# A change to a kernel

A Trainium2 kernel in Tile. Each change is traced through the code before it is run; then its result is given, and at the end why.

## The inputs

From the reference program:

~~~python
D_MODEL = 1024
BATCH = 1
SEQ = 512
DEPTH = 2
N_MIXERS = 2
N_MLSTM_LAYERS = (DEPTH + 1) // 2
N_CONV_LAYERS = DEPTH // 2
M_HEADS = 4
M_DV = D_MODEL // M_HEADS
M_DQK = M_DV // 2
M_QK_WIDTH = 2 * M_HEADS * M_DQK
M_V_WIDTH = M_HEADS * M_DV
M_IN_WIDTH = M_QK_WIDTH + M_V_WIDTH + M_V_WIDTH + 2 * M_HEADS
M_CONV_K = 4
M_CHUNK = 64
FGATE_BIAS = 3.0
C_KERNEL = 31
D_FF = 2816
F_CONV_K = 3
EPS = 1e-6
kernel_name = "hybrid_mlstm_conformer_convffn"
_first_inputs = setup_inputs
_narrow_inputs = setup_inputs
~~~

The reference program's inputs, by name, type and shape:

~~~text
x: float32 [1, 512, 1024]
norm_mix: float32 [2, 1024]
norm_ffn: float32 [2, 1024]
norm_final: float32 [1024]
m_w_in: float32 [1, 1024, 3080]
m_conv_w: float32 [1, 4, 1024]
m_conv_b: float32 [1, 1024]
m_b_gates: float32 [1, 8]
m_head_norm: float32 [1, 1024]
m_w_out: float32 [1, 1024, 1024]
c_w_in: float32 [1, 1024, 2048]
c_b_in: float32 [1, 2048]
c_dw_w: float32 [1, 31, 1024]
c_dw_b: float32 [1, 1024]
c_ln_g: float32 [1, 1024]
c_ln_b: float32 [1, 1024]
c_w_out: float32 [1, 1024, 1024]
c_b_out: float32 [1, 1024]
f_w_up: float32 [2, 1024, 5632]
f_conv_w: float32 [2, 3, 5632]
f_conv_b: float32 [2, 5632]
f_w_down: float32 [2, 2816, 1024]
~~~

## The kernel

This version passes the check below.

~~~python
import numpy as np
from contextlib import ExitStack
import concourse.bass as bass
import concourse.tile as tile
from concourse import mybir
from concourse.masks import make_identity
from concourse._compat import with_exitstack
F32 = mybir.dt.float32
F32R = mybir.dt.float32r
AF = mybir.ActivationFunctionType
ALU = mybir.AluOpType
P = 128
T = 512
D = 1024
KD = D // P
FF = 2816
NF = FF // P
NH = 4
DV = 256
NTB = T // P
CK = 31
EPS = 1e-6
QSCALE = 128.0 ** -0.5
NEG = -1.0e30
NPH = 4
NTAU = T // NPH
NJ = (CK + 2 * NPH - 3) // NPH
GR = 68
_COLS = {}
_off = 0
for _n, _w in [("norm_mix", 16), ("norm_ffn", 16), ("norm_final", 8), ("mconv_w", 32),
               ("mconv_b", 8), ("head_norm", 8), ("c_b_in", 16), ("dw_w", 8 * CK),
               ("dw_b", 8), ("ln_g", 8), ("ln_b", 8), ("c_b_out", 8),
               ("fconv_w", 2 * 44 * 3), ("fconv_b", 88), ("b_gates", 1)]:
    _COLS[_n] = _off
    _off += _w
NPAR = _off
@with_exitstack
def hybrid_trunk(ctx, tc, x_in, par_in, tph_in, wg_in, wv_in, wqk_in, wo_in, mout_in, cin_in,
                 cout_in, up_in, down_in, out):
    nc = tc.nc
    V, A, G, PE = nc.vector, nc.scalar, nc.gpsimd, nc.tensor
    const = ctx.enter_context(tc.tile_pool(name="const", bufs=1))
    wraw = ctx.enter_context(tc.tile_pool(name="wraw", bufs=4))
    wsp = ctx.enter_context(tc.tile_pool(name="wsp", bufs=3))
    work = ctx.enter_context(tc.tile_pool(name="work", bufs=1))
    psum = ctx.enter_context(tc.tile_pool(name="psum", bufs=6, space=bass.MemoryType.PSUM))
    psms = ctx.enter_context(tc.tile_pool(name="psms", bufs=2, space=bass.MemoryType.PSUM))
    uid = [0]
    def nm(s):
        uid[0] += 1
        return f"{s}_{uid[0]}"
    def bank():
        return psum.tile([P, T], F32, tag="mm", name=nm("mm"))
    def small():
        return psms.tile([P, T], F32, tag="ms", name=nm("ms"))
    par = const.tile([P, NPAR], F32, name="par")
    nc.scalar.dma_start(out=par[:, :16], in_=par_in[:, :16])
    def pcol(name, i):
        o = _COLS[name] + i
        return par[:, o : o + 1]
    xall = const.tile([P, KD, T], F32, name="xall")
    xt = [xall[:, m, :] for m in range(KD)]
    ident = const.tile([P, P], F32, name="ident")
    make_identity(nc, ident)
    ones = const.tile([P, P], F32, name="ones")
    G.memset(ones, 1.0)
    invd = const.tile([P, P], F32, name="invd")
    G.memset(invd, 1.0 / D)
    onesr = const.tile([P, P], F32R, name="onesr")
    A.copy(onesr, ones)
    invdr = const.tile([P, P], F32R, name="invdr")
    A.copy(invdr, invd)
    mhalf = const.tile([P, 4], F32, name="mhalf")
    G.memset(mhalf, -0.5)
    seq = []
    for h in range(2):
        for u in range(4):
            seq.append((wv_in[h, u], 1024))
        if h == 0:
            seq.append((wg_in, KD * 36))
    for what in "q0 o0 o1 q1 o2 o3 q2 o4 q3 o5 o6 o7".split():
        i = int(what[1])
        if what[0] == "q":
            seq += [(wqk_in[i], 1024), (wqk_in[4 + i], 1024)]
        else:
            seq.append((wo_in[i], 1024))
    for m in range(8):
        seq.append((mout_in[m], 1024))
    def ffn_units(l):
        for j in range(NF):
            seq.append((up_in[l, j], 1024))
            seq.append((up_in[l, NF + j], 1024))
        for m in range(8):
            for k0, k1 in ((0, 8), (8, 16), (16, 22)):
                seq.append((down_in[l, m, :, k0 * P : k1 * P], (k1 - k0) * P))
    ffn_units(0)
    for j in range(8):
        seq += [(cin_in[j], 1024), (cin_in[8 + j], 1024)]
    for m in range(8):
        seq.append((cout_in[m], 1024))
    ffn_units(1)
    st = {"dma": 0, "split": 0, "get": 0}
    raws, splits = {}, {}
    def feed_to(ndma, nsplit):
        while st["dma"] < min(ndma, len(seq)):
            i = st["dma"]
            ap, n = seq[i]
            r = wraw.tile([P, 1024], F32, tag="wr", name=f"wr{i}")
            nc.sync.dma_start(out=r[:, :n], in_=ap)
            raws[i] = r
            st["dma"] += 1
        while st["split"] < min(nsplit, len(seq)):
            i = st["split"]
            n = seq[i][1]
            r = raws.pop(i)
            hi = wsp.tile([P, 1024], F32R, tag="wh", name=f"wh{i}")
            lo = wsp.tile([P, 1024], F32R, tag="wl", name=f"wl{i}")
            st["last"] = A.copy(hi[:, :n], r[:, :n])
            V.tensor_tensor(out=lo[:, :n], in0=r[:, :n], in1=hi[:, :n], op=ALU.subtract)
            splits[i] = (hi, lo)
            st["split"] += 1
    def next_unit():
        i = st["get"]
        feed_to(i + 4, i + 2)
        st["get"] += 1
        return splits.pop(i)
    def mm3(ps, lh, ll, rh, rl, start, stop):
        PE.matmul(ps, lh, rh, start=start, stop=False)
        PE.matmul(ps, lh, rl, start=False, stop=False)
        PE.matmul(ps, ll, rh, start=False, stop=stop)
    xh = [None] * KD
    xl = [None] * KD
    class Norm:
        acc = None
    def norm_split(m, g):
        x = xt[m]
        xh[m] = const.tile([P, T], F32R, tag=f"xh{m}", name=nm(f"xh{m}"))
        xl[m] = const.tile([P, T], F32R, tag=f"xl{m}", name=nm(f"xl{m}"))
        A.mul(xh[m], x, g)
        V.scalar_tensor_tensor(out=xl[m], in0=x, scalar=g, in1=xh[m].bitcast(F32),
                               op0=ALU.mult, op1=ALU.subtract)
    def norm_prep(nrm, m, g):
        norm_split(m, g)
        norm_sq(nrm, m, slice(0, T))
    def norm_sq(nrm, m, c):
        if m == 0 and c.start == 0:
            nrm.acc = work.tile([P, T], F32, tag="acc", name=nm("acc"))
        if m == 0:
            A.activation(nrm.acc[:, c], xt[m][:, c], AF.Square)
            return
        sq = work.tile([P, T], F32, tag="tmp", name=nm("sq"), bufs=4)
        A.activation(sq[:, c], xt[m][:, c], AF.Square)
        e = G if m < KD - 1 else V
        e.tensor_tensor(out=nrm.acc[:, c], in0=nrm.acc[:, c], in1=sq[:, c], op=ALU.add)
    def blocks(t, c):
        return t[:, c].rearrange("p (a b) -> p a b", b=P)
    def to_rows(src, c, tag):
        nb = (c.stop - c.start) // P
        dg = work.tile([P, T], F32, tag="tmp", name=nm("dg"), bufs=4)
        V.tensor_tensor(out=blocks(dg, c), in0=src,
                        in1=ident[:].unsqueeze(1).to_broadcast([P, nb, P]), op=ALU.mult)
        r4 = work.tile([P, NTB], F32, tag=tag, name=nm(tag))
        V.tensor_reduce(out=r4[:, :nb], in_=blocks(dg, c), op=ALU.add, axis=mybir.AxisListType.X)
        return r4
    def from_rows(r4, nb, pb):
        hl = work.tile([P, 2, NTB], F32R, tag="hl", name=nm("hl"))
        V.tensor_copy(hl[:, 0, :nb], r4[:, :nb])
        V.tensor_tensor(out=hl[:, 1, :nb], in0=r4[:, :nb], in1=hl[:, 0, :nb], op=ALU.subtract)
        for i in range(2):
            dg = work.tile([P, NTB, P], F32R, tag="tmp", name=nm("dgr"), bufs=4)
            v = V.tensor_tensor(out=dg[:, :nb], in0=ident[:].unsqueeze(1).to_broadcast([P, nb, P]),
                            in1=hl[:, i, :nb].bitcast(F32).unsqueeze(2).to_broadcast([P, nb, P]),
                            op=ALU.mult)
            PE.matmul(pb, onesr, dg[:, :nb].rearrange("p a b -> p (a b)"), start=i == 0, stop=i == 1)
        return v
    def col_mean(ps, t, c, w):
        h = work.tile([P, T], F32R, tag="tmp", name=nm("ch"), bufs=4)
        l = work.tile([P, T], F32R, tag="tmp", name=nm("cl"), bufs=4)
        A.copy(h[:, c], t[:, c])
        V.tensor_tensor(out=l[:, c], in0=t[:, c], in1=h[:, c], op=ALU.subtract)
        PE.matmul(ps, w, h[:, c], start=True, stop=False)
        PE.matmul(ps, w, l[:, c], start=False, stop=True)
    def rsqrt4(r4, nb, tag):
        o4 = work.tile([P, NTB], F32, tag=tag, name=nm(tag))
        G.tensor_tensor(out=o4[:, :nb], in0=r4[:, :nb], in1=mhalf[:, :nb], op=ALU.pow)
        return o4
    def row_sums(ps, ts, c, w):
        nb = (c.stop - c.start) // P
        for i, t in enumerate(ts):
            for b in range(nb):
                s = slice(c.start + b * P, c.start + (b + 1) * P)
                PE.matmul(ps[:, 2 * b : 2 * b + 2], t[:, s], w[:, :2], start=i + b == 0,
                          stop=i == len(ts) - 1 and b == nb - 1)
    def norm_rows(nrm, c):
        n = c.stop - c.start
        ps = small()
        col_mean(ps[:, :n], nrm.acc, c, invdr)
        r4 = to_rows(ps[:, :n].rearrange("p (a b) -> p a b", b=P), c, "ms4")
        V.tensor_scalar(out=r4[:, : n // P], in0=r4[:, : n // P], scalar1=EPS, scalar2=None,
                        op0=ALU.add)
        return rsqrt4(r4, n // P, "rs4")
    hooks = []
    def run_hook():
        if hooks:
            hooks.pop(0)()
    def norm_finish(nrm):
        def first():
            rs["mid"] = norm_rows(nrm, slice(0, T))
        def second():
            rs["r4"] = rs["mid"]
            pb = small()
            from_rows(rs["r4"], NTB, pb)
            rs["b"] = work.tile([P, T], F32, tag="rsb", name=nm("rsb"))
            A.copy(rs["b"], pb)
        hooks.extend([first, second])
    rs = {}
    nrm = Norm()
    first = wraw.tile([P, 1024], F32, tag="wr", name="wr0")
    for c in range(2):
        cs = slice(c * T, c * T + T)
        nc.sync.dma_start(out=first[:, cs], in_=seq[0][0][:, cs])
        nc.sync.dma_start(out=xt[c], in_=x_in[c])
    for m in range(2, KD):
        nc.sync.dma_start(out=xt[m], in_=x_in[m])
    hi = wsp.tile([P, 1024], F32R, tag="wh", name="wh0")
    lo = wsp.tile([P, 1024], F32R, tag="wl", name="wl0")
    for c in range(2):
        cs = slice(c * T, c * T + T)
        A.copy(hi[:, cs], first[:, cs])
        V.tensor_tensor(out=lo[:, cs], in0=first[:, cs], in1=hi[:, cs], op=ALU.subtract)
        norm_split(c, pcol("norm_mix", c))
    splits[0] = (hi, lo)
    st["dma"] = st["split"] = 1
    feed_to(2, 1)
    nc.scalar.dma_start(out=par[:, 16:], in_=par_in[:, 16:])
    for m in range(2, 4):
        norm_split(m, pcol("norm_mix", m))
    feed_to(4, 2)
    for m in range(4, KD):
        norm_split(m, pcol("norm_mix", m))
    feed_to(4, 3)
    with tc.issue_after(st["last"].ins):
        for m in range(KD):
            norm_sq(nrm, m, slice(0, T))
    norm_finish(nrm)
    mctx = ExitStack()
    mp = mctx.enter_context(tc.tile_pool(name="mlstm", bufs=1))
    fm = mp.tile([P, 5 * P], F32, name="fm")
    G.memset(fm, NEG)
    G.affine_select(out=fm[:, P : 2 * P], in_=fm[:, P : 2 * P], pattern=[[1, P]], base=0,
                    channel_multiplier=-1, compare_op=ALU.not_equal, fill=0.0)
    self_ = mp.tile([GR, 2 * NH, P], F32, tag="hn", name="self", bufs=2)
    G.memset(self_, 0.0)
    for b, base in ((0, -64), (NH, -32 + NH)):
        G.affine_select(out=self_[:, b : b + NH, :], in_=self_[:, b : b + NH, :],
                        pattern=[[1, NH], [0, P]], base=64 if b == 0 else 32,
                        channel_multiplier=-1, compare_op=ALU.not_equal, fill=1.0)
    sel = mp.tile([GR, 2 * NH, P], F32R, name="sel")
    A.copy(sel, self_)
    st4 = mp.tile([GR, T], F32, name="st4")
    G.memset(st4, 0.0)
    VW = DV + 2
    vh = [mp.tile([P, NTB, VW], F32R, tag=f"vgh{h}", name=f"vh{h}") for h in range(NH)]
    vl = [mp.tile([P, NTB, VW], F32R, tag=f"vgl{h}", name=f"vl{h}") for h in range(NH)]
    for h in range(NH):
        V.memset(vh[h][:, :, DV:VW].bitcast(F32), 1.0)
        V.memset(vl[h][:, :, DV:VW].bitcast(F32), 0.0)
    def v_pair(hp):
        pv = [bank() for _ in range(NTB)]
        for u in range(4):
            wh, wl = next_unit()
            for kk in range(2):
                k = 2 * u + kk
                c = slice(kk * T, (kk + 1) * T)
                for tb in range(NTB):
                    s = slice(tb * P, (tb + 1) * P)
                    mm3(pv[tb], xh[k][:, s], xl[k][:, s], wh[:, c], wl[:, c], k == 0, k == KD - 1)
                if k >= 6:
                    run_hook()
        return pv
    def v_store(hp, pv):
        for tb in range(NTB):
            for i in range(2):
                h = 2 * hp + i
                o = vh[h][:, tb, :DV]
                src = pv[tb][:, i * DV : (i + 1) * DV]
                A.mul(o, src, rs["r4"][:, tb : tb + 1])
                V.scalar_tensor_tensor(out=vl[h][:, tb, :DV], in0=src,
                                       scalar=rs["r4"][:, tb : tb + 1], in1=o.bitcast(F32),
                                       op0=ALU.mult, op1=ALU.subtract)
    pv = v_pair(0)
    wgh, wgl = next_unit()
    pg = small()
    for k in range(KD):
        c = slice(k * 36, (k + 1) * 36)
        mm3(pg[:36, :], wgh[:, c], wgl[:, c], xh[k], xl[k], k == 0, k == KD - 1)
    v_store(0, pv)
    V.tensor_tensor(out=pg[:36, :], in0=pg[:36, :], in1=rs["b"][:36, :], op=ALU.mult)
    A.activation(st4[:36, :], pg[:36, :], AF.Identity,
                 bias=par[:36, _COLS["b_gates"] : _COLS["b_gates"] + 1])
    gt = [mp.tile([36, T], F32, tag="se", name=f"gt{i}", bufs=4)[32:36, :] for i in range(4)]
    zf, (ga, gu, gl, gr) = st4[32:36, :], gt
    V.scalar_tensor_tensor(out=ga, in0=zf, scalar=-1.0, in1=zf, op0=ALU.mult, op1=ALU.max)
    A.activation(ga, ga, AF.Exp, scale=-1.0)
    V.tensor_scalar(out=gu, in0=ga, scalar1=1.0, scalar2=None, op0=ALU.add)
    A.activation(gl, gu, AF.Ln)
    A.activation(gr, gl, AF.Exp, scale=-1.0)
    V.scalar_tensor_tensor(out=gu, in0=gu, scalar=-1.0, in1=ga, op0=ALU.add, op1=ALU.subtract)
    V.tensor_tensor(out=gu, in0=gu, in1=gr, op=ALU.mult)
    V.tensor_tensor(out=gl, in0=gl, in1=gu, op=ALU.subtract)
    lfr = mp.tile([4, T], F32, tag="cv", name="lfr", bufs=2)
    V.scalar_tensor_tensor(out=lfr, in0=zf, scalar=0.0, in1=gl, op0=ALU.min, op1=ALU.subtract)
    A.copy(st4[64:68, :], lfr)
    V.tensor_tensor_scan(st4[32:36, :], lfr, st4[0:4, :], 0.0, ALU.add, ALU.max)
    sth = mp.tile([GR, T], F32R, name="sth")
    stl = mp.tile([GR, T], F32R, name="stl")
    A.copy(sth, st4)
    V.tensor_tensor(out=stl, in0=st4, in1=sth, op=ALU.subtract)
    v_store(1, v_pair(1))
    pt = small()
    for tb in range(NTB):
        PE.transpose(pt[:, tb * GR : (tb + 1) * GR], st4[:, tb * P : (tb + 1) * P], ident[:GR, :GR])
    ptv = pt[:, : NTB * GR].rearrange("p (a b) -> p a b", a=NTB)
    li4 = mp.tile([P, NTB, NH], F32, name="li4")
    emn = mp.tile([P, NTB, NH], F32, name="emn")
    V.tensor_copy(li4, ptv[:, :, 0:4])
    A.activation(emn, ptv[:, :, 32:36], AF.Exp, scale=-1.0)
    def conv_taps(u, t, w, k):
        for s in range(1, k):
            V.scalar_tensor_tensor(out=t[:, s:], in0=u[:, : T - s], scalar=w(k - 1 - s),
                                   in1=t[:, s:], op0=ALU.mult, op1=ALU.add)
    def proj(units, ps):
        wh, wl = units
        for k in range(KD):
            c = slice(k * P, (k + 1) * P)
            mm3(ps, wh[:, c], wl[:, c], xh[k], xl[k], k == 0, k == KD - 1)
            if k == 5:
                run_hook()
    def qk_block(m):
        ps = bank()
        proj(next_unit(), ps)
        V.tensor_tensor(out=ps, in0=ps, in1=rs["b"], op=ALU.mult)
        t = mp.tile([P, T], F32, tag="cv", name=nm("cv"), bufs=2)
        A.activation(t, ps, AF.Identity, scale=pcol("mconv_w", m * 4 + 3), bias=pcol("mconv_b", m))
        conv_taps(ps, t, lambda i: pcol("mconv_w", m * 4 + i), 4)
        A.activation(t, t, AF.Silu)
        a = mp.tile([P, T], F32R, tag="qkh", name=nm("qkh"), bufs=4)
        b = mp.tile([P, T], F32R, tag="qkl", name=nm("qkl"), bufs=4)
        A.copy(a, t)
        V.tensor_tensor(out=b, in0=t, in1=a, op=ALU.subtract)
        return a, b
    sig = [None] * 8
    def o_block(m):
        ps = bank()
        proj(next_unit(), ps)
        V.tensor_tensor(out=ps, in0=ps, in1=rs["b"], op=ALU.mult)
        sig[m] = mp.tile([P, T], F32, tag="sig", name=nm("sig"), bufs=4)
        A.activation(sig[m], ps, AF.Sigmoid)
    T0 = [0, 128, 256, 256]
    def att_decay(h):
        plf, pm = small(), small()
        for p, i in ((plf, h), (pm, NH + h)):
            PE.matmul(p, sel[:, i, :], sth, start=True, stop=False)
            PE.matmul(p, sel[:, i, :], stl, start=False, stop=True)
        es = []
        for i in range(NTB):
            t0 = T0[i]
            w = T - t0
            o = P + t0 - i * P
            e = mp.tile([P, T], F32, tag="se", name=nm("se"), bufs=4)
            V.tensor_tensor_scan(e[:, :w], plf[:, t0:], fm[:, o : o + w], NEG, ALU.add, ALU.max)
            es.append((i, t0, w, e))
        for i, t0, w, e in es:
            V.scalar_tensor_tensor(out=e[:, :w], in0=e[:, :w], scalar=li4[:, i, h : h + 1],
                                   in1=pm[:, t0:], op0=ALU.add, op1=ALU.subtract)
            A.activation(e[:, :w], e[:, :w], AF.Exp)
        return es
    def att_scores(es, q, k):
        qh, ql = q
        kh, kl = k
        res = []
        for i, t0, w, e in es:
            ps = bank()
            s = slice(i * P, (i + 1) * P)
            mm3(ps[:, :w], kh[:, s], kl[:, s], qh[:, t0:], ql[:, t0:], True, True)
            V.scalar_tensor_tensor(out=e[:, :w], in0=ps[:, :w], scalar=QSCALE, in1=e[:, :w],
                                   op0=ALU.mult, op1=ALU.mult)
            a = mp.tile([P, w], F32R, tag=f"sh{i}", name=nm("sh"))
            b = mp.tile([P, w], F32R, tag=f"sl{i}", name=nm("sl"))
            A.copy(a[:, :w], e[:, :w])
            V.tensor_tensor(out=b[:, :w], in0=e[:, :w], in1=a[:, :w], op=ALU.subtract)
            res.append((a, b, t0))
        return res
    gh, gl_ = [], []
    def att_out(h, S):
        hn = mp.tile([P, NTB, DV], F32, tag="hn", name=nm("hn"), bufs=2)
        sc = mp.tile([P, 3, NTB], F32, tag="sc", name=nm("sc"), bufs=2)
        ssq, dn, rr = sc[:, 0], sc[:, 1], sc[:, 2]
        pvs = []
        for j in range(NTB):
            pv = bank()
            for i in range(j + 1):
                a, b, t0 = S[i]
                s = slice(j * P - t0, (j + 1) * P - t0)
                mm3(pv[:, :VW], a[:, s], b[:, s], vh[h][:, i, :], vl[h][:, i, :], i == 0, i == j)
            den, d1 = pv[:, DV : DV + 1], dn[:, j : j + 1]
            V.scalar_tensor_tensor(out=d1, in0=den, scalar=-1.0, in1=emn[:, j, h : h + 1],
                                   op0=ALU.mult, op1=ALU.max)
            V.tensor_tensor(out=d1, in0=den, in1=d1, op=ALU.max)
            scr = mp.tile([P, DV], F32, tag="scr", name=nm("scr"))
            A.activation(scr, pv[:, :DV], AF.Square, scale=DV ** -0.5,
                         accum_out=ssq[:, j : j + 1])
            pvs.append(pv)
        V.tensor_tensor(out=dn, in0=dn, in1=dn, op=ALU.mult)
        V.scalar_tensor_tensor(out=rr, in0=dn, scalar=EPS, in1=ssq, op0=ALU.mult, op1=ALU.add)
        rn = rsqrt4(rr, NTB, "rn")
        for j in range(NTB):
            A.mul(hn[:, j, :], pvs[j][:, :DV], rn[:, j : j + 1])
        return h, hn
    def att_close(h, hn):
        th = mp.tile([P, 2, T], F32R, tag=f"vgh{h}", name=f"gh{h}")
        tl = mp.tile([P, 2, T], F32R, tag=f"vgl{h}", name=f"gl{h}")
        for c in range(2):
            ch = 2 * h + c
            gh.append(th[:, c, :])
            gl_.append(tl[:, c, :])
            pt = bank()
            for j in range(NTB):
                PE.transpose(pt[:, j * P : (j + 1) * P], hn[:, j, c * P : (c + 1) * P], ident)
            V.scalar_tensor_tensor(out=pt, in0=pt, scalar=pcol("head_norm", ch), in1=sig[ch],
                                   op0=ALU.mult, op1=ALU.mult)
            A.copy(gh[ch], pt)
            V.tensor_tensor(out=gl_[ch], in0=pt, in1=gh[ch], op=ALU.subtract)
    def qk(h):
        return qk_block(h), qk_block(4 + h)
    E = att_decay(0)
    q = qk(0)
    o_block(0)
    o_block(1)
    S = att_scores(E, *q)
    E = att_decay(1)
    q = qk(1)
    H0 = att_out(0, S)
    o_block(2)
    o_block(3)
    S = att_scores(E, *q)
    att_close(*H0)
    E = att_decay(2)
    q = qk(2)
    H1 = att_out(1, S)
    o_block(4)
    S = att_scores(E, *q)
    att_close(*H1)
    E = att_decay(3)
    q = qk(3)
    H2 = att_out(2, S)
    o_block(5)
    S = att_scores(E, *q)
    att_close(*H2)
    o_block(6)
    H3 = att_out(3, S)
    o_block(7)
    att_close(*H3)
    def out_proj(srch, srcl, bias, g):
        nrm = Norm()
        w2 = next_unit(), next_unit()
        p2 = bank(), bank()
        for k in range(KD):
            c = slice(k * P, (k + 1) * P)
            for (wh, wl), ps in zip(w2, p2):
                mm3(ps, wh[:, c], wl[:, c], srch[k], srcl[k], k == 0, k == KD - 1)
        for m in range(8):
            if m < 2:
                ps = p2[m]
            else:
                ps = bank()
                wh, wl = next_unit()
                for k in range(KD):
                    c = slice(k * P, (k + 1) * P)
                    mm3(ps, wh[:, c], wl[:, c], srch[k], srcl[k], k == 0, k == KD - 1)
            if bias is None:
                V.tensor_tensor(out=xt[m], in0=ps, in1=xt[m], op=ALU.add)
            else:
                V.scalar_tensor_tensor(out=xt[m], in0=ps, scalar=pcol(bias, m), in1=xt[m],
                                       op0=ALU.add, op1=ALU.add)
            norm_prep(nrm, m, pcol(*g(m)))
        norm_finish(nrm)
    out_proj(gh, gl_, None, lambda m: ("norm_ffn", m))
    mctx.close()
    def ffn(l, g=None, last=False):
        fctx = ExitStack()
        fp = fctx.enter_context(tc.tile_pool(name=nm("ffn"), bufs=1))
        yh = fp.tile([P, NF, T], F32R, name=nm("yh"))
        yl = fp.tile([P, NF, T], F32R, name=nm("yl"))
        for j in range(NF):
            pa, pb = bank(), bank()
            proj(next_unit(), pa)
            proj(next_unit(), pb)
            ta = fp.tile([P, T], F32, tag="ta", name=nm("ta"), bufs=2)
            tb = fp.tile([P, T], F32, tag="tb", name=nm("tb"), bufs=2)
            both = ((pa, ta, l * 44 + j), (pb, tb, l * 44 + NF + j))
            for ps, t, m in both:
                V.tensor_tensor(out=ps, in0=ps, in1=rs["b"], op=ALU.mult)
                A.activation(t, ps, AF.Identity, scale=pcol("fconv_w", m * 3 + 2),
                             bias=pcol("fconv_b", m))
            for s in (1, 2):
                for ps, t, m in both:
                    V.scalar_tensor_tensor(out=t[:, s:], in0=ps[:, : T - s],
                                           scalar=pcol("fconv_w", m * 3 + 2 - s),
                                           in1=t[:, s:], op0=ALU.mult, op1=ALU.add)
            A.activation(ta, ta, AF.Silu)
            V.tensor_tensor(out=ta, in0=ta, in1=tb, op=ALU.mult)
            A.copy(yh[:, j, :], ta)
            V.tensor_tensor(out=yl[:, j, :], in0=ta, in1=yh[:, j, :], op=ALU.subtract)
        nrm = Norm()
        for m in range(8):
            ps = bank()
            if last and m == KD - 1:
                units = [next_unit() for _ in range(3)]
                for i in range(5, KD - 1):
                    A.mul(xt[i], xt[i], pcol("norm_final", i))
                def finish(p2, c2):
                    V.tensor_tensor(out=xt[m][:, c2], in0=p2[:, :256], in1=xt[m][:, c2], op=ALU.add)
                    sq = work.tile([P, T], F32, tag="tmp", name=nm("sq"), bufs=4)
                    A.activation(sq[:, c2], xt[m][:, c2], AF.Square)
                    A.mul(xt[m][:, c2], xt[m][:, c2], pcol("norm_final", m))
                    yield
                    pr = small()
                    row_sums(pr, (nrm.acc, sq), c2, invd)
                    r4 = work.tile([P, NTB], F32, tag="ms4", name=nm("ms4"))
                    V.tensor_scalar(out=r4[:, :2], in0=pr[:, 0:4:2], scalar1=EPS, scalar2=None,
                                    op0=ALU.add)
                    r4 = rsqrt4(r4, 2, "rs4")
                    yield
                    pb = small()
                    from_rows(r4, 2, pb[:, :256])
                    rb = work.tile([P, 256], F32, tag="rsb", name=nm("rsb"))
                    A.copy(rb, pb[:, :256])
                    for i in (0, 5, 1, 6, 2, 7, 3, 4):
                        if i >= 5:
                            G.tensor_tensor(out=xt[i][:, c2], in0=xt[i][:, c2], in1=rb, op=ALU.mult)
                        else:
                            V.scalar_tensor_tensor(out=xt[i][:, c2], in0=xt[i][:, c2],
                                                   scalar=pcol("norm_final", i), in1=pb[:, :256],
                                                   op0=ALU.mult, op1=ALU.mult)
                    for i0, i1, q in ((0, 3, nc.sync), (3, 6, nc.scalar), (6, 8, nc.sync)):
                        q.dma_start(out=out[i0:i1].rearrange("m p t -> p m t")[:, :, c2],
                                    in_=xall[:, i0:i1, c2])
                pend = iter(())
                for hf in range(2):
                    c2 = slice(hf * 256, hf * 256 + 256)
                    p2 = ps if hf == 0 else bank()
                    for k in range(NF):
                        wh, wl = units[k // 8]
                        c = slice((k % 8) * P, (k % 8 + 1) * P)
                        mm3(p2[:, :256], wh[:, c], wl[:, c], yh[:, k, c2], yl[:, k, c2],
                            k == 0, k == NF - 1)
                        if k in (3, 17):
                            next(pend, None)
                    for _ in pend:
                        pass
                    pend = finish(p2, c2)
                    next(pend)
                for _ in pend:
                    pass
                break
            for k0, k1 in ((0, 8), (8, 16), (16, 22)):
                wh, wl = next_unit()
                for k in range(k0, k1):
                    c = slice((k - k0) * P, (k - k0 + 1) * P)
                    mm3(ps, wh[:, c], wl[:, c], yh[:, k, :], yl[:, k, :], k == 0, k == NF - 1)
            V.tensor_tensor(out=xt[m], in0=ps, in1=xt[m], op=ALU.add)
            if last:
                norm_sq(nrm, m, slice(0, T))
            else:
                norm_prep(nrm, m, pcol(*g(m)))
        if not last:
            norm_finish(nrm)
        fctx.close()
    ffn(0, lambda m: ("norm_mix", 8 + m))
    cctx = ExitStack()
    cp = cctx.enter_context(tc.tile_pool(name="conv", bufs=1))
    DVE_CH, POOL_CH, PE_CH = (0, 2, 4), (1,), (3, 5, 6, 7)
    NV, NG = 5, 4
    p128 = cp.tile([P, P], F32, name="p128")
    G.memset(p128, 1.0 / P)
    pdvr = cp.tile([P, P], F32R, name="pdvr")
    A.copy(pdvr, p128)
    cacc = {c: cp.tile([P, T], F32, name=f"cacc{c}") for c in range(8)}
    tph = cp.tile([P, 8 * 4 * NJ * NPH], F32, name="tph")
    nc.sync.dma_start(out=tph, in_=tph_in)
    msk4 = cp.tile([P, P // NPH, 1], F32, name="msk4")
    V.tensor_reduce(out=msk4[:, :, 0], in_=ident.rearrange("p (a b) -> p a b", b=NPH), op=ALU.add,
                    axis=mybir.AxisListType.X)
    def glu(j, perm):
        pa, pb = bank(), bank()
        proj(next_unit(), pa)
        background(NV, NG)
        proj(next_unit(), pb)
        sg = cp.tile([P, T], F32, tag="sg", name=nm("sg"), bufs=2)
        V.tensor_tensor(out=pb, in0=pb, in1=rs["b"], op=ALU.mult)
        V.tensor_tensor(out=pa, in0=pa, in1=rs["b"], op=ALU.mult)
        A.activation(sg, pb, AF.Sigmoid, bias=pcol("c_b_in", 8 + j))
        u = cp.tile([P, T], F32, tag="u", name=nm("u"), bufs=4)
        if perm:
            V.scalar_tensor_tensor(
                out=u.rearrange("p (q t) -> p t q", q=NPH),
                in0=pa.rearrange("p (t q) -> p t q", q=NPH), scalar=pcol("c_b_in", j),
                in1=sg.rearrange("p (t q) -> p t q", q=NPH), op0=ALU.add, op1=ALU.mult)
        else:
            V.scalar_tensor_tensor(out=u, in0=pa, scalar=pcol("c_b_in", j), in1=sg, op0=ALU.add,
                                   op1=ALU.mult)
        return u
    def dw(j, i):
        return pcol("dw_w", j * CK + i)
    def conv_start(j, u):
        A.activation(cacc[j], u, AF.Identity, scale=dw(j, CK - 1), bias=pcol("dw_b", j))
    def pool_tap(j, u, s):
        p = cp.tile([P, T], F32, tag="cprod", name=nm("cprod"), bufs=2)
        A.mul(p[:, s:], u[:, : T - s], dw(j, CK - 1 - s))
        G.tensor_tensor(out=cacc[j][:, s:], in0=cacc[j][:, s:], in1=p[:, s:], op=ALU.add)
    def dve_tap(j, u, s):
        V.scalar_tensor_tensor(out=cacc[j][:, s:], in0=u[:, : T - s],
                               scalar=dw(j, CK - 1 - s), in1=cacc[j][:, s:],
                               op0=ALU.mult, op1=ALU.add)
    def toeplitz(j):
        n = 4 * NJ
        toe = cp.tile([P, 4, NJ, P], F32, tag="toe", name=nm("toe"), bufs=2)
        o = j * n * NPH
        a = tph[:, o : o + n * NPH].rearrange("p (n q) -> p n q", q=NPH)
        b = P // NPH
        for g in range(4):
            G.tensor_tensor(
                out=toe[:, g].rearrange("p n (c q) -> p n c q", q=NPH),
                in0=msk4[:].unsqueeze(1).to_broadcast([P, NJ, b, NPH]),
                in1=a[:, g * NJ : (g + 1) * NJ].unsqueeze(2).to_broadcast([P, NJ, b, NPH]),
                op=ALU.mult)
        return toe
    def shuffle(u):
        us = cp.tile([P, 4, NJ - 1 + NTAU], F32, tag="us", name=nm("us"), bufs=2)
        G.memset(us[:, :, : NJ - 1], 0.0)
        up = u.rearrange("p (q t) -> p q t", q=NPH)
        for g in range(4):
            nc.scalar.dma_start(out=us[:, g, NJ - 1 :], in_=up[32 * g : 32 * g + 32])
        return us
    def conv_pe(j, us, toe):
        back = cacc[j].rearrange("p (q t) -> p q t", q=NPH)
        for hf in range(2):
            ps = bank()
            for g in range(2):
                for i in range(NJ):
                    PE.matmul(ps[:, g * NTAU : (g + 1) * NTAU], toe[:, 2 * hf + g, i, :],
                              us[:, 2 * hf + g, NJ - 1 - i : NJ - 1 - i + NTAU],
                              start=i == 0, stop=i == NJ - 1)
            co = cp.tile([P, 2, NTAU], F32, tag="co", name=nm("co"), bufs=4)
            A.copy(co.rearrange("p g t -> p (g t)"), ps[:, : 2 * NTAU])
            for g in range(2):
                o = 32 * (2 * hf + g)
                (nc.scalar if g == 0 else nc.sync).dma_start(out=back[o : o + 32], in_=co[:, g])
    vtaps, gtaps = [], []
    def background(nv, ng):
        for q, n, f in ((vtaps, nv, dve_tap), (gtaps, ng, pool_tap)):
            for _ in range(min(n, len(q))):
                f(*q.pop(0))
    kb = cp.tile([P, T], F32, name="kb")
    s1 = cp.tile([P, T], F32, name="s1")
    s2 = cp.tile([P, T], F32, name="s2")
    d = {}
    FIRST, LAST = PE_CH[0], PE_CH[-1]
    def shift():
        d[FIRST] = cp.tile([P, T], F32, name=f"d{FIRST}")
        A.activation(d[FIRST].rearrange("p (t q) -> p t q", q=NPH),
                     cacc[FIRST].rearrange("p (q t) -> p t q", q=NPH), AF.Identity,
                     bias=pcol("dw_b", FIRST))
        pk = small()
        col_mean(pk, d[FIRST], slice(0, T), pdvr)
        A.copy(kb, pk)
        V.tensor_tensor(out=d[FIRST], in0=d[FIRST], in1=kb, op=ALU.subtract)
        G.tensor_copy(s1, d[FIRST])
        A.activation(s2, d[FIRST], AF.Square)
    def stats(j, e):
        if j in PE_CH:
            d[j] = cp.tile([P, T], F32, name=f"d{j}")
            V.scalar_tensor_tensor(
                out=d[j].rearrange("p (t q) -> p t q", q=NPH),
                in0=cacc[j].rearrange("p (q t) -> p t q", q=NPH), scalar=pcol("dw_b", j),
                in1=kb.rearrange("p (t q) -> p t q", q=NPH), op0=ALU.add, op1=ALU.subtract)
        else:
            d[j] = cacc[j]
            e.tensor_tensor(out=d[j], in0=cacc[j], in1=kb, op=ALU.subtract)
        sq = cp.tile([P, T], F32, tag="csq", name=nm("csq"), bufs=2)
        A.activation(sq, d[j], AF.Square)
        if j != LAST:
            e.tensor_tensor(out=s1, in0=s1, in1=d[j], op=ALU.add)
            e.tensor_tensor(out=s2, in0=s2, in1=sq, op=ALU.add)
        return sq
    PLAN = {
        5: [lambda: conv_pe(3, *us[3])],
        6: [shift],
        13: [lambda: stats(1, G)],
        14: [lambda: stats(0, G), lambda: stats(5, G)],
        15: [lambda: stats(2, G), lambda: stats(6, V)],
    }
    us = {}
    for j in range(8):
        u = glu(j, j in PE_CH)
        if j in PE_CH:
            us[j] = shuffle(u), toeplitz(j)
        else:
            conv_start(j, u)
            (vtaps if j in DVE_CH else gtaps).extend((j, u, s) for s in range(1, CK))
        background(NV, NG)
        for f in PLAN.get(j, ()):
            f()
    for j in PE_CH[1:]:
        background(2 * NV, 2 * NG)
        conv_pe(j, *us[j])
        for f in PLAN.get(j + 8, ()):
            f()
    background(999, 999)
    stats(4, V)
    sq = stats(LAST, V)
    pr1, pr2, pmu = small(), small(), bank()
    row_sums(pr1, (s1, d[LAST]), slice(0, T), invd)
    row_sums(pr2, (s2, sq), slice(0, T), invd)
    vm = work.tile([P, 3, NTB], F32, tag="vm", name="vm")
    V.tensor_copy(vm[:, 0], pr1[:, 0:8:2])
    V.tensor_tensor(out=vm[:, 1], in0=vm[:, 0], in1=vm[:, 0], op=ALU.mult)
    V.tensor_tensor(out=vm[:, 1], in0=pr2[:, 0:8:2], in1=vm[:, 1], op=ALU.subtract)
    v1 = V.tensor_scalar(out=vm[:, 1], in0=vm[:, 1], scalar1=0.0, scalar2=EPS, op0=ALU.max,
                         op1=ALU.add)
    from_rows(vm[:, 0], NTB, pmu)
    lr4 = rsqrt4(vm[:, 1], NTB, "rs4")
    plr = small()
    v2 = from_rows(lr4, NTB, plr)
    lrb, mub = plr, pmu
    for after, js in ((v1, (0,)), (v2, (1, 2, 3, 4, 5, 6, 7))):
        with tc.issue_after(after.ins):
            for j in js:
                V.tensor_tensor(out=d[j], in0=d[j], in1=mub, op=ALU.subtract)
    zht = cp.tile([P, KD, T], F32R, tag="toe", name="zht", bufs=2)
    zlt = cp.tile([P, KD, T], F32R, tag="toe", name="zlt", bufs=2)
    zh = [zht[:, c, :] for c in range(KD)]
    zl = [zlt[:, c, :] for c in range(KD)]
    for j in range(8):
        V.tensor_tensor(out=d[j], in0=d[j], in1=lrb, op=ALU.mult)
        A.activation(d[j], d[j], AF.Silu, scale=pcol("ln_g", j), bias=pcol("ln_b", j))
        A.copy(zh[j], d[j])
        V.tensor_tensor(out=zl[j], in0=d[j], in1=zh[j], op=ALU.subtract)
    out_proj(zh, zl, "c_b_out", lambda m: ("norm_ffn", 8 + m))
    cctx.close()
    ffn(1, last=True)
def _layout(inputs):
    f = {k: np.asarray(v) for k, v in inputs.items()}
    def ch(a):
        a = a.reshape(a.shape[:-1] + (-1, P))
        return np.moveaxis(a, -1, 0).reshape(P, -1)
    def taps(w):
        k, c = w.shape
        return w.reshape(k, c // P, P).transpose(2, 1, 0).reshape(P, -1)
    def cols(w, n=P):
        k, c = w.shape
        return w.reshape(k // P, P, c // n, n).transpose(2, 1, 0, 3).reshape(c // n, P, -1)
    bg = np.zeros((P, 1), np.float32)
    bg[0:4, 0], bg[32:36, 0] = f["m_b_gates"][0][:4], f["m_b_gates"][0][4:]
    dw = f["c_dw_w"][0].reshape(CK, KD, 4, P // 4)
    dph = np.zeros((P // NPH, NPH, KD, 4, NJ, NPH), np.float32)
    for p in range(NPH):
        for j in range(NJ):
            for q in range(NPH):
                lag = NPH * j + q - p
                if 0 <= lag < CK:
                    dph[:, p, :, :, j, q] = dw[CK - 1 - lag].transpose(2, 0, 1)
    par = np.concatenate([
        ch(f["norm_mix"]), ch(f["norm_ffn"]), ch(f["norm_final"]),
        taps(f["m_conv_w"][0]), ch(f["m_conv_b"][0]), ch(f["m_head_norm"][0]),
        ch(f["c_b_in"][0]), taps(f["c_dw_w"][0]), ch(f["c_dw_b"][0]),
        ch(f["c_ln_g"][0]), ch(f["c_ln_b"][0]), ch(f["c_b_out"][0]),
        taps(f["f_conv_w"][0]), taps(f["f_conv_w"][1]), ch(f["f_conv_b"]),
        bg,
    ], axis=1)
    w = f["m_w_in"][0]
    wv = w[:, D : 2 * D].reshape(4, 2, P, 2, T).transpose(3, 0, 2, 1, 4).reshape(2, 4, P, -1)
    wg = np.zeros((P, KD, 36), np.float32)
    wg[:, :, 0:4] = w[:, 3 * D : 3 * D + 4].reshape(KD, P, 4).transpose(1, 0, 2)
    wg[:, :, 32:36] = w[:, 3 * D + 4 :].reshape(KD, P, 4).transpose(1, 0, 2)
    wg = wg.reshape(P, -1)
    arrs = [
        f["x"][0].T.reshape(KD, P, T), par, dph.reshape(P, -1), wg, wv, cols(w[:, :D]), cols(w[:, 2 * D : 3 * D]),
        cols(f["m_w_out"][0]), cols(f["c_w_in"][0]), cols(f["c_w_out"][0]),
        np.stack([cols(f["f_w_up"][l]) for l in range(2)]),
        np.stack([cols(f["f_w_down"][l]) for l in range(2)]),
    ]
    return [np.ascontiguousarray(a) for a in arrs]
_OUTS = [((KD, P, T), "float32")]
def kernel(**inputs):
    import concourse.bacc as _bacc
    import concourse.tile as _tile
    from concourse import mybir as _mybir
    from concourse.bass_utils import run_bass_kernel_spmd as _run
    nc = _bacc.Bacc("TRN2", target_bir_lowering=False, num_devices=1)
    arrays, args = {}, []
    for i, a in enumerate(_layout(inputs)):
        arrays[f"in_{i}_dram"] = a
        args.append(nc.dram_tensor(f"in_{i}_dram", a.shape, _mybir.dt.from_np(a.dtype), kind="ExternalInput").ap())
    for i, (shape, dtype) in enumerate(_OUTS):
        dt = _mybir.dt.from_np(np.dtype(dtype))
        args.append(nc.dram_tensor(f"out_{i}_dram", shape, dt, kind="ExternalOutput").ap())
    with _tile.TileContext(nc, schedule_with_timeline_sim=True) as tc:
        hybrid_trunk(tc, *args)
    r = _run(nc, [arrays], core_ids=[0])
    o = r.results[0]["out_0_dram"]
    return np.ascontiguousarray(o.reshape(D, T).T).reshape(1, T, D)
~~~

## The check

Each version is built for the chip and then run in the instruction-level simulator with its race detector on. The run must end, and the outputs must be finite and agree with the reference within bounds. A version can fail by a data race, a semaphore race, a deadlock, NaN or inf, wrong values, a read of memory that it has not written, or a refusal by the build. The simulator fills memory that was never written with NaN and refuses most reads of bytes that still belong to an earlier tile. Tile gives a tile its slot at its first write; tiles of one tag take their slots in the order in which the code first writes them, while other ready work may be reordered; a deadlock over slots is found when the kernel is built.

## Change 1, to the kernel above

~~~diff
--- before.py
+++ after.py
@@ -582,7 +582,8 @@
     cctx = ExitStack()
     cp = cctx.enter_context(tc.tile_pool(name="conv", bufs=1))
     DVE_CH, POOL_CH, PE_CH = (0, 2, 4), (1,), (3, 5, 6, 7)
-    NV, NG = 5, 4
+    NV, NG, NG4, NPRE = 5, 4, 9, 1
+    cacc2 = cp.tile([P, T], F32, name="cacc2")
     p128 = cp.tile([P, P], F32, name="p128")
     G.memset(p128, 1.0 / P)
     pdvr = cp.tile([P, P], F32R, name="pdvr")
@@ -619,7 +620,8 @@
     def pool_tap(j, u, s):
         p = cp.tile([P, T], F32, tag="cprod", name=nm("cprod"), bufs=2)
         A.mul(p[:, s:], u[:, : T - s], dw(j, CK - 1 - s))
-        G.tensor_tensor(out=cacc[j][:, s:], in0=cacc[j][:, s:], in1=p[:, s:], op=ALU.add)
+        a = cacc2 if j == 4 else cacc[j]
+        G.tensor_tensor(out=a[:, s:], in0=a[:, s:], in1=p[:, s:], op=ALU.add)
     def dve_tap(j, u, s):
         V.scalar_tensor_tensor(out=cacc[j][:, s:], in0=u[:, : T - s],
                                scalar=dw(j, CK - 1 - s), in1=cacc[j][:, s:],
@@ -688,10 +690,10 @@
                 in1=kb.rearrange("p (t q) -> p t q", q=NPH), op0=ALU.add, op1=ALU.subtract)
         else:
             d[j] = cacc[j]
-            e.tensor_tensor(out=d[j], in0=cacc[j], in1=kb, op=ALU.subtract)
+            (e or V).tensor_tensor(out=d[j], in0=cacc[j], in1=kb, op=ALU.subtract)
         sq = cp.tile([P, T], F32, tag="csq", name=nm("csq"), bufs=2)
         A.activation(sq, d[j], AF.Square)
-        if j != LAST:
+        if e is not None:
             e.tensor_tensor(out=s1, in0=s1, in1=d[j], op=ALU.add)
             e.tensor_tensor(out=s2, in0=s2, in1=sq, op=ALU.add)
         return sq
@@ -709,7 +711,13 @@
             us[j] = shuffle(u), toeplitz(j)
         else:
             conv_start(j, u)
-            (vtaps if j in DVE_CH else gtaps).extend((j, u, s) for s in range(1, CK))
+            if j == 4:
+                A.mul(cacc2[:, 1:], u[:, : T - 1], dw(j, CK - 2))
+                G.memset(cacc2[:, 0:1], 0.0)
+                for s in range(2, CK):
+                    (gtaps if s < 2 + NG4 else vtaps).append((j, u, s))
+            else:
+                (vtaps if j in DVE_CH else gtaps).extend((j, u, s) for s in range(1, CK))
         background(NV, NG)
         for f in PLAN.get(j, ()):
             f()
@@ -719,11 +727,12 @@
         for f in PLAN.get(j + 8, ()):
             f()
     background(999, 999)
-    stats(4, V)
-    sq = stats(LAST, V)
+    G.tensor_tensor(out=cacc[4], in0=cacc[4], in1=cacc2, op=ALU.add)
+    sq4 = stats(4, None)
+    sq7 = stats(LAST, None)
     pr1, pr2, pmu = small(), small(), bank()
-    row_sums(pr1, (s1, d[LAST]), slice(0, T), invd)
-    row_sums(pr2, (s2, sq), slice(0, T), invd)
+    row_sums(pr1, (s1, d[4], d[LAST]), slice(0, T), invd)
+    row_sums(pr2, (s2, sq4, sq7), slice(0, T), invd)
     vm = work.tile([P, 3, NTB], F32, tag="vm", name="vm")
     V.tensor_copy(vm[:, 0], pr1[:, 0:8:2])
     V.tensor_tensor(out=vm[:, 1], in0=vm[:, 0], in1=vm[:, 0], op=ALU.mult)
@@ -735,16 +744,16 @@
     plr = small()
     v2 = from_rows(lr4, NTB, plr)
     lrb, mub = plr, pmu
-    for after, js in ((v1, (0,)), (v2, (1, 2, 3, 4, 5, 6, 7))):
-        with tc.issue_after(after.ins):
-            for j in js:
-                V.tensor_tensor(out=d[j], in0=d[j], in1=mub, op=ALU.subtract)
     zht = cp.tile([P, KD, T], F32R, tag="toe", name="zht", bufs=2)
     zlt = cp.tile([P, KD, T], F32R, tag="toe", name="zlt", bufs=2)
     zh = [zht[:, c, :] for c in range(KD)]
     zl = [zlt[:, c, :] for c in range(KD)]
+    after = v1
     for j in range(8):
-        V.tensor_tensor(out=d[j], in0=d[j], in1=lrb, op=ALU.mult)
+        with tc.issue_after(after.ins):
+            after = V.tensor_tensor(out=d[j], in0=d[j], in1=mub, op=ALU.subtract)
+        with tc.issue_after((v2 if j < NPRE else after).ins):
+            after = V.tensor_tensor(out=d[j], in0=d[j], in1=lrb, op=ALU.mult)
         A.activation(d[j], d[j], AF.Silu, scale=pcol("ln_g", j), bias=pcol("ln_b", j))
         A.copy(zh[j], d[j])
         V.tensor_tensor(out=zl[j], in0=d[j], in1=zh[j], op=ALU.subtract)
~~~

### Trace

1. The diff, hunk by hunk.
   - Constants: NG4=9 and NPRE=1, plus a new `cacc2` of [128, 512] F32 (2048 B per partition) in pool `conv`.
   - `pool_tap`: channel 4 accumulates into `cacc2`.
   - `stats`: `e` may be None, which uses Vector for the subtraction and skips the adds into `s1`/`s2`.
   - Main loop, j=4: `cacc2` is seeded, then taps are divided between `gtaps` and `vtaps`.
   - Tail: `cacc[4] += cacc2` on GpSimd; `sq4` and `sq7` (tag `csq`) are kept; `row_sums` takes three tiles.
   - Normalisation: the mean subtraction moves into the per-channel loop, with chained `issue_after`; `zht`/`zlt` (tag `toe`) are created earlier in the text.

2. Space. Does 2048 B more fit? Bytes per partition, padded to 32:
   - `const`: par 737 columns, 2948 padded to 2976; xall 16384; five 512 tiles 2560; mhalf 32; xh/xl 32768. Sum 54720.
   - `wraw` 16384, `wsp` 24576.
   - `work`: acc 2048, tmp 8192, rsb 2048, hl/ms4/rs4/rn 128, vm 64. Sum 12480.
   - Base is 108160.
   - `conv` before: p128+pdvr 1024, cacc 16384, tph 8·4·9·4·4 = 4608, msk4 128, sg 4096, u 8192, cprod 4096, toe 2·18432 = 36864, us 2·2176 = 4352, co 4096, kb/s1/s2 6144, four d tiles 8192, csq 4096. Sum 102272.
   - With `cacc2`: 104320, total 212480.

   The Trainium skill's SBUF page gives 224 − 16, about 208 KiB, so a few hundred bytes remain. For comparison the `mlstm` pool, summed the same way: fm 2560, hn 8192, sel 4096, st4 2048, vgh/vgl 33024, se 8192, cv 4096, sth/stl 4096, li4/emn 128, qkh/qkl 16384, sig 8192, sh/sl 11264, sc 128, scr 1024. Sum 103424, total 211584, in a version that builds. The new peak is 896 B above that one and within the limit. Small builder constants outside these pools are not printed, so a slight risk stays.

3. Tap coverage for channel 4. `conv_start(4, u)` covers s=0 with `dw(j, CK-1)` and the bias. `A.mul(cacc2[:, 1:], u[:, : T - 1], dw(j, CK - 2))` is s=1: index CK-1-1 = 29, correct. `range(2, CK)` gives 29 taps: s=2..10 (9) go to `gtaps`, s=11..30 (20) to `vtaps`. 1+9+20 = 30, none twice.

4. Is any byte of `cacc2` read before its write? Column 0 comes from `G.memset(cacc2[:, 0:1], 0.0)`, columns 1..511 from the multiply. Both precede the first channel-4 `pool_tap`, which cannot be popped until the append. `cprod[:, :s]` is never read. The final add reads all 512 columns, all written.

5. Slots of tag `u` (bufs 4): does a tap on an old u come after its slot's next first write?
   - u0: Vector taps done are 5 after j=0, 15 after j=1, 25 after j=2, and 30 inside glu(3). u4 is written later.
   - u1: GpSimd taps are 4, 12, 20, 28 after j=1..4. `background` inside glu(5) takes the last 2 plus 2 of channel 4, before u5 is written.
   - u2: channel 2 has 5 after j=3, 15, 25, then 30 inside glu(6), before u6 is written.
   - u3 is read only by the shuffle at j=3.
   - u4 has no successor.

   Channel 4's GpSimd taps number 2 inside glu(5), 6 after j=5, and 9 inside glu(6). Its Vector taps are 5 after j=6, 15 after j=7, and 20 at the first `background(10, 8)`. No slot cycle forms.

6. Do planned `stats` calls see finished channels? `stats(1, G)` runs at key 13, after all of channel 1's taps; channels 0 and 2 finished earlier. `PLAN` passes only G or V, never None, so the five calls for 1, 0, 5, 2, 6 still add to `s1`/`s2`. With channel 3 from `shift`, six channels are in the sums; `row_sums(pr1, (s1, d[4], d[LAST]))` and `(s2, sq4, sq7)` supply 4 and 7. All eight are counted once.

7. `G.tensor_tensor(out=cacc[4], ...)` uses SBUF operands only, legal on GpSimd. It follows `background(999, 999)` in the text and depends on Vector's last tap into `cacc[4]`; Tile tracks that. `stats(4, None)` then reads the merged tile, and `(e or V)` resolves to Vector. For j=7 the PE branch calls V directly and never touches `e`.

8. Tag `csq`, bufs 2: `sq4` and `sq7` are both live until `row_sums(pr2, ...)`. Their predecessors are from channels 2 and 6, each released by its `s2` add. `sq7` does not need `sq4`'s slot, so nothing blocks.

9. PSUM bits in `row_sums` with three tiles. i=0, b=0 has start=True and clears the bank's bits; b=1..3 at columns 2:4, 4:6, 6:8 find them clear and overwrite. i=1 and i=2 have start=False and accumulate; the stop falls on i=2, b=3. By the Trainium skill's PSUM page this is the disjoint-column idiom with one clearing matmul. The groups in `pr1` and `pr2` use different banks. The reads `pr1[:, 0:8:2]` hit written columns.

10. Reordered tail. Could the ordering edges form a cycle? sub0 follows v1 and needs `pmu` from the first `from_rows`. mul0 follows v2 and needs `plr`; v2 needs lr4, which needs vm, and neither reads d[0] after sub0. sub1 follows mul0, mul1 follows sub1, up to mul7. All edges run forward in program order. `V.tensor_tensor` returns an object with `.ins`, the same kind of value as `v2`. These edges only place instructions; the in-place d[j] dependences, including the PE reads of d[4] and d[7] before their subtractions, are ordinary tracked ones.

11. Operands and slots in that loop. Each Vector instruction has at most one PSUM input (`mub` or `lrb`), inside the one-PSUM-input rule. `mub` and `lrb` now live until channel 7. `small()` order is pr1, pr2, plr with 2 slots: plr takes pr1's after its copy into vm. The next `small()` is in a hook after out_proj starts, later than mul7. The `mm` tag has 6 banks; out_proj's banks wait at worst on sub7, and sub7 waits on no out_proj result, since `xt` additions need zh[7] first.

12. `zht` and `zlt` still get slots at first write, `A.copy(zh[0])` and the subtraction, when toe6 and toe7 have been read by `conv_pe`. 16384 B fits the 18432 B slot. Arithmetic per channel remains (d − mean)·rstd, then Silu.

13. Weighing. The values are only reassociated in fp32, no cycle or unwritten read was found, and the accesses are tracked. The thinnest place is space, a few hundred bytes under the limit. The riskiest new access is the merge read of `cacc2`, closed by the memset of column 0 and the s=1 multiply. A pass is expected, with a refusal for space as the main alternative.

Verdict before the run: it passes the check (chance of passing: 88 in 100).

### Result

The version deadlocked.

~~~text
DeadlockException: Deadlock detected!
Tile cacc2_4484 (needed by I-4998, InstMemset from kernel.py::716) is waiting for a slot of tag 'cacc2' (without tag= or offset=, a tile's tag is its name) of pool 'conv' (bufs=1); all of that tag's slots are held by cacc2_4491.
Tile cprod_455_5117 (needed by I-5118, InstActivation from kernel.py::622) is waiting for a slot of tag 'cprod' of pool 'conv' (bufs=2); all of that tag's slots are held by cprod_449_5059, cprod_450_5062.
Tile wh120_5728 (needed by I-5730, InstTensorCopy from kernel.py::119) is waiting for a slot of tag 'wh' of pool 'wsp' (bufs=3); all of that tag's slots are held by wh117_5325, wh118_5650, wh119_5656.
Tile wr124_5804 (needed by I-5805, InstDMACopy from kernel.py::110) is waiting for a slot of tag 'wr' of pool 'wraw' (bufs=4); all of that tag's slots are held by wr120_5648, wr121_5654, wr122_5726, wr123_5765.
If the tiles on a line above must be live at the same time, raise bufs= for their tag or give some of them another tag.
  line 819, in kernel: with _tile.TileContext(nc, schedule_with_timeline_sim=True) as tc:
~~~

## Trying a fix

The first line says that `cacc2_4484`, wanted by the memset `G.memset(cacc2[:, 0:1], 0.0)`, waits for a slot of tag `cacc2` in pool `conv`, bufs=1, held by `cacc2_4491`. Without tag= the tag is the name. The dict `cacc` names its tiles `f"cacc{c}"`, so channel 2's accumulator is also `cacc2`; the change's new name collides with it. Channel 2 fills the slot at j=2 and, as `d[2]`, is read until the final loop. The new tile asks at j=4 and feeds the merge before that loop. The `cprod`, `wh` and `wr` lines are likely work piled up behind. A repair needs a separate slot. A fresh tag would leave a few hundred bytes; `work`'s `acc` slot is idle between the norm hook in `glu(0)` and `out_proj`, and costs nothing.

~~~diff
--- before.py
+++ after.py
@@ -584,5 +584,5 @@
     DVE_CH, POOL_CH, PE_CH = (0, 2, 4), (1,), (3, 5, 6, 7)
     NV, NG, NG4, NPRE = 5, 4, 9, 1
-    cacc2 = cp.tile([P, T], F32, name="cacc2")
+    cacc2 = work.tile([P, T], F32, tag="acc", name="caccg")
     p128 = cp.tile([P, P], F32, name="p128")
     G.memset(p128, 1.0 / P)
~~~

Channel 2 alone now holds tag `cacc2`. The earlier `acc` tile has its last read in the first hook, inside `glu(0)`; the new one is written from j=4 and last read by the merge. The next `acc` write is in `out_proj`, which needs `zh`, and `zh` needs that merge. No cycle forms and the space stays as in the passing kernel. The remaining risk is a fault in the reordered tail that the deadlock hid. Chance of passing: 91 in 100.

The patched version passed the check.

The run confirms that moving the scratch tile off channel 2's slot removes the deadlock, and that no later fault was hidden behind it; the patched version was not run on a chip. The patch cures the fault and keeps every part of the change. It puts no new wait on the next `acc` write, which already depends on the merge through `zh`. Another place is a distinct name in `conv`, for 2048 B more.

## Why change 1 failed

The message states the deciding rule: without `tag=` or `offset=`, a tile's tag is its name. Before the change, `cacc0` to `cacc7` were each unique in the pool. The loop that frees channel 2's tile needs `mub`, from `row_sums` over d[4], which needs `cacc[4] += cacc2`. That merge needs the scratch tile that is waiting, so the cycle is closed.

On a chip. The build stops while the instructions are being ordered, so no program exists and nothing reaches a chip.

The trace in hindsight. Step 4 asked only whether `cacc2` is written before it is read. Step 5 ended "No slot cycle forms" after walking tag `u` alone. No step asked which tag the new tile takes; step 1 listed it as simply new. That a tile with no `tag=` shares slots by its name was not checked.

Step 2 counted 2048 B for `cacc2`; with the shared tag the failing version adds none, so the total is 210432 rather than 212480. The patched version adds none either, because it takes the `acc` slot, so its run does not test the count of 212480. Step 13 named space as the thinnest place, which was not the fault. Step 10 looked for a cycle among ordering edges only, and step 7 took the merge as merely tracked. The tap counts and PSUM idiom in steps 3, 5, 6 and 9 recount correctly.

To carry over. When a change adds a tile without `tag=`, compare its name with every tag in the same pool, both those given by `tag=` and those taken from names, expanding f-strings such as `f"cacc{c}"`. If one matches, check whether more tiles of that tag must be live together than it has slots; with `bufs=1`, two are too many.
